# Splitting the attention value product into high and low float32r parts, with a re-laid head workspace, two-part scaling of x and an early Sqrt table load

A Trainium2 kernel in raw Bass, reviewed for correctness before it was run.

## The reference

~~~python
import jax, jax.numpy as jnp
from jax import lax
import numpy as np
D_MODEL = 2048
BATCH = 1
SEQ = 512
DEPTH = 1
PLE_DIM = 256
ATTN_HEADS = 8
HEAD_DIM = 128
ATTN_WIDTH = ATTN_HEADS * HEAD_DIM
MOBA_BLOCK = 256
MOBA_TOPK = 3
QUERY_CHUNK = 16
LRU_WIDTH = 1024
LRU_BLOCKS = 8
LRU_BLOCK_DIM = LRU_WIDTH // LRU_BLOCKS
CONV_WIDTH = 4
LRU_C = 8.0
EPS = 1e-6
NEG = -1e30
IN_SPLITS = (ATTN_WIDTH, ATTN_WIDTH, ATTN_WIDTH, ATTN_WIDTH, LRU_WIDTH, LRU_WIDTH, D_MODEL, D_MODEL)
D_IN = sum(IN_SPLITS)
kernel_name = "moba_rglru_gated_hybrid"
def rms_norm(x, g):
    xf = x.astype(jnp.float32)
    y = xf * lax.rsqrt(jnp.mean(xf * xf, axis=-1, keepdims=True) + EPS)
    return (y * g.astype(jnp.float32)).astype(x.dtype)
def moba_attention(q, k, v):
    B, S, H, Dh = q.shape
    nblk = -(-S // MOBA_BLOCK)
    S_pad = nblk * MOBA_BLOCK
    pad = ((0, 0), (0, S_pad - S), (0, 0), (0, 0))
    q, k, v = [jnp.pad(t, pad).transpose(0, 2, 1, 3) for t in (q, k, v)]
    kb = k.reshape(B, H, nblk, MOBA_BLOCK, Dh)
    vb = v.reshape(B, H, nblk, MOBA_BLOCK, Dh)
    k_mean = jnp.mean(kb.astype(jnp.float32), axis=3)
    gate = jnp.einsum('bhsd,bhnd->bhsn', q.astype(jnp.float32), k_mean)
    qblk = jnp.arange(S_pad) // MOBA_BLOCK
    past = jnp.arange(nblk)[None, :] < qblk[:, None]
    gate = jnp.where(past, gate, NEG)
    n_sel = min(MOBA_TOPK, max(nblk - 1, 1))
    _, sel = lax.top_k(gate, n_sel)
    sel_valid = sel < qblk[:, None]
    n_chunk = S_pad // QUERY_CHUNK
    def to_chunks(t):
        return jnp.moveaxis(t.reshape(B, H, n_chunk, QUERY_CHUNK, *t.shape[3:]), 2, 0)
    starts = jnp.arange(n_chunk, dtype=jnp.int32) * QUERY_CHUNK
    scale = Dh ** -0.5
    gather = jax.vmap(jax.vmap(lambda blocks, idx: blocks[idx]))
    def chunk_fn(args):
        qc, sc, vc, start = args
        cblk = start // MOBA_BLOCK
        k_own = lax.dynamic_index_in_dim(kb, cblk, axis=2, keepdims=False)
        v_own = lax.dynamic_index_in_dim(vb, cblk, axis=2, keepdims=False)
        k_sel = gather(kb, sc)
        v_sel = gather(vb, sc)
        s_own = jnp.einsum('bhqd,bhld->bhql', qc, k_own, preferred_element_type=jnp.float32) * scale
        qpos = start + jnp.arange(QUERY_CHUNK)
        kpos = cblk * MOBA_BLOCK + jnp.arange(MOBA_BLOCK)
        s_own = jnp.where(kpos[None, :] <= qpos[:, None], s_own, NEG)
        s_sel = jnp.einsum('bhqd,bhqkld->bhqkl', qc, k_sel, preferred_element_type=jnp.float32) * scale
        s_sel = jnp.where(vc[..., None], s_sel, NEG)
        s = jnp.concatenate([s_own, s_sel.reshape(B, H, QUERY_CHUNK, n_sel * MOBA_BLOCK)], axis=-1)
        pr = jax.nn.softmax(s, axis=-1).astype(v.dtype)
        p_own = pr[..., :MOBA_BLOCK]
        p_sel = pr[..., MOBA_BLOCK:].reshape(B, H, QUERY_CHUNK, n_sel, MOBA_BLOCK)
        return (jnp.einsum('bhql,bhld->bhqd', p_own, v_own)
                + jnp.einsum('bhqkl,bhqkld->bhqd', p_sel, v_sel))
    out = lax.map(chunk_fn, (to_chunks(q), to_chunks(sel), to_chunks(sel_valid), starts))
    out = jnp.moveaxis(out, 0, 2).reshape(B, H, S_pad, Dh)[:, :, :S]
    return out.transpose(0, 2, 1, 3)
def causal_depthwise_conv(x, w, b):
    y = lax.conv_general_dilated(x, w[:, None, :], window_strides=(1,),
                                 padding=[(CONV_WIDTH - 1, 0)],
                                 dimension_numbers=('NWC', 'WIO', 'NWC'),
                                 feature_group_count=x.shape[-1])
    return y + b
def rg_lru(x, w_r, b_r, w_i, b_i, lam):
    B, S, W = x.shape
    xb = x.reshape(B, S, LRU_BLOCKS, LRU_BLOCK_DIM)
    r = jax.nn.sigmoid(jnp.einsum('bsnd,nde->bsne', xb, w_r).reshape(B, S, W) + b_r)
    i = jax.nn.sigmoid(jnp.einsum('bsnd,nde->bsne', xb, w_i).reshape(B, S, W) + b_i)
    log_a = -LRU_C * r.astype(jnp.float32) * jax.nn.softplus(-lam.astype(jnp.float32))
    a = jnp.exp(log_a)
    mult = jnp.sqrt(-jnp.expm1(2.0 * log_a))
    u = mult * (i * x).astype(jnp.float32)
    def combine(left, right):
        a1, b1 = left
        a2, b2 = right
        return a1 * a2, a2 * b1 + b2
    _, h = lax.associative_scan(combine, (a, u), axis=1)
    return h.astype(x.dtype)
def setup_inputs(seed: int = 0) -> dict:
    key = jax.random.key(seed)
    ks = jax.random.split(key, 20)
    n = jax.random.normal
    f32 = jnp.float32
    u = jax.random.uniform(ks[11], (DEPTH, LRU_WIDTH), f32, 0.9, 0.999)
    s = u ** (1.0 / LRU_C)
    lru_lambda = jnp.log(s) - jnp.log1p(-s)
    return {
        "x": n(ks[0], (BATCH, SEQ, D_MODEL), f32),
        "p": n(ks[1], (DEPTH, BATCH, SEQ, PLE_DIM), f32),
        "norm_g": 1.0 + 0.02 * n(ks[2], (DEPTH, D_MODEL), f32),
        "w_in": n(ks[3], (DEPTH, D_MODEL, D_IN), f32) * D_MODEL ** -0.5,
        "q_norm_g": 1.0 + 0.02 * n(ks[4], (DEPTH, HEAD_DIM), f32),
        "k_norm_g": 1.0 + 0.02 * n(ks[5], (DEPTH, HEAD_DIM), f32),
        "conv_w": n(ks[6], (DEPTH, CONV_WIDTH, LRU_WIDTH), f32) * CONV_WIDTH ** -0.5,
        "conv_b": 0.01 * n(ks[7], (DEPTH, LRU_WIDTH), f32),
        "lru_wr": n(ks[8], (DEPTH, LRU_BLOCKS, LRU_BLOCK_DIM, LRU_BLOCK_DIM), f32) * LRU_BLOCK_DIM ** -0.5,
        "lru_br": 0.01 * n(ks[9], (DEPTH, LRU_WIDTH), f32),
        "lru_wi": n(ks[10], (DEPTH, LRU_BLOCKS, LRU_BLOCK_DIM, LRU_BLOCK_DIM), f32) * LRU_BLOCK_DIM ** -0.5,
        "lru_bi": 0.01 * n(ks[12], (DEPTH, LRU_WIDTH), f32),
        "lru_lambda": lru_lambda,
        "w_up_attn": n(ks[13], (DEPTH, ATTN_WIDTH, D_MODEL), f32) * ATTN_WIDTH ** -0.5,
        "w_up_lru": n(ks[14], (DEPTH, LRU_WIDTH, D_MODEL), f32) * LRU_WIDTH ** -0.5,
        "w_out": n(ks[15], (DEPTH, D_MODEL, D_MODEL), f32) * D_MODEL ** -0.5,
        "ple_norm_g": 1.0 + 0.02 * n(ks[16], (DEPTH, D_MODEL), f32),
        "w_ple_gate": n(ks[17], (DEPTH, D_MODEL, D_MODEL), f32) * D_MODEL ** -0.5,
        "b_ple_gate": 0.01 * n(ks[18], (DEPTH, D_MODEL), f32),
        "w_ple": n(ks[19], (DEPTH, PLE_DIM, D_MODEL), f32) * PLE_DIM ** -0.5,
    }
def reference(x, p, norm_g, w_in, q_norm_g, k_norm_g, conv_w, conv_b, lru_wr, lru_br,
              lru_wi, lru_bi, lru_lambda, w_up_attn, w_up_lru, w_out, ple_norm_g,
              w_ple_gate, b_ple_gate, w_ple):
    B, S, _ = x.shape
    split_points = [int(v) for v in np.cumsum(IN_SPLITS)[:-1]]
    for l in range(DEPTH):
        h = rms_norm(x, norm_g[l])
        proj = jnp.einsum('bsd,de->bse', h, w_in[l])
        q, k, v, g_attn, xr, g_lru, m_attn, m_lru = jnp.split(proj, split_points, axis=-1)
        q = rms_norm(q.reshape(B, S, ATTN_HEADS, HEAD_DIM), q_norm_g[l])
        k = rms_norm(k.reshape(B, S, ATTN_HEADS, HEAD_DIM), k_norm_g[l])
        v = v.reshape(B, S, ATTN_HEADS, HEAD_DIM)
        ya = moba_attention(q, k, v).reshape(B, S, ATTN_WIDTH) * jax.nn.silu(g_attn)
        xr = causal_depthwise_conv(xr, conv_w[l], conv_b[l])
        yb = rg_lru(xr, lru_wr[l], lru_br[l], lru_wi[l], lru_bi[l], lru_lambda[l]) * jax.nn.silu(g_lru)
        ua = jnp.einsum('bse,ed->bsd', ya, w_up_attn[l])
        ub = jnp.einsum('bse,ed->bsd', yb, w_up_lru[l])
        merged = jax.nn.sigmoid(m_attn) * ua + jax.nn.sigmoid(m_lru) * ub
        x = x + jnp.einsum('bsd,de->bse', merged, w_out[l])
        pg = jax.nn.sigmoid(jnp.einsum('bsd,de->bse', rms_norm(x, ple_norm_g[l]), w_ple_gate[l]) + b_ple_gate[l])
        x = x + jnp.einsum('bsk,kd->bsd', p[l], w_ple[l]) * pg
    return x
_drawn_inputs = setup_inputs
def setup_inputs(seed=0):
    import zlib
    import numpy as np
    out = dict(_drawn_inputs(seed))
    spreads = {}
    factors = {'norm_g': 8.0,
     'q_norm_g': 8.0,
     'k_norm_g': 8.0,
     'conv_b': 14.285,
     'lru_br': 64.0,
     'lru_bi': 64.0,
     'ple_norm_g': 64.0,
     'b_ple_gate': 64.0,
     'p': 3.145,
     'w_ple_gate': 4.711,
     'w_ple': 3.149}
    for name, (base, spread) in spreads.items():
        noise = np.random.default_rng([zlib.crc32(name.encode()), seed]).standard_normal(out[name].shape)
        drawn = base * np.exp(spread * noise) if base else spread * noise
        out[name] = __import__('jax').numpy.asarray(drawn.astype(out[name].dtype))
    for name, factor in factors.items():
        out[name] = (out[name] * factor).astype(out[name].dtype)
    return out
~~~

## The kernel before

This version passed the check below.

Parts that the change does not touch are left out, as marked.

~~~python
from contextlib import ExitStack
import concourse.bass as bass
from concourse import mybir
F32 = mybir.dt.float32
F32R = mybir.dt.float32r
BF16 = mybir.dt.bfloat16
ALU = mybir.AluOpType
ACT = mybir.ActivationFunctionType
AX_X = mybir.AxisListType.X
P = 128
SEQ = 512
TT = SEQ // P
DM = 2048
KC = DM // P
HEADS = 8
WIDTH = HEADS * P
PLE = 256
PC = PLE // P
CONV = 4
LRU_C = 8.0
EPS = 1e-6
NEG = -1e30
TINY = 2.0 ** -116
SCALE = float(P) ** -0.5
SLAB = 1024
STAGES = 4
SPLITS = 2
HALF = SLAB // P
PAIR = SLAB // SEQ
COLG = DM // SEQ
OFF_Q, OFF_K, OFF_V, OFF_GA, OFF_XR, OFF_GL = (i * WIDTH for i in range(6))
OFF_MA = 6 * WIDTH
OFF_ML = OFF_MA + DM
PARTS = (OFF_K, OFF_Q, OFF_V, OFF_XR, OFF_GA, OFF_GL)
A_SLABS = 2 * len(PARTS)
B_SLABS = 6
C_SLABS = KC // PAIR
# ... lines 38 to 41 left out
MERGED_PAIRS = (range(0, 2), range(2, 4), range(4, KC // 2))
END = D0 + COLG * C_SLABS
HROWS = 8
R_NORM = HEADS * HROWS
R_PLE = R_NORM + KC
R_QG = R_PLE + KC
R_KG = R_QG + 1
ROWS = R_KG + 1
H_CB, H_BR, H_BI, H_LAM, H_PC, H_NC = 4, 5, 6, 7, 8, 9
HCOLS = 10
ATANH = [1.0 / n for n in range(17, 1, -2)]
def layer(nc, x, p, norm_g, w_in, q_norm_g, k_norm_g, conv_w, conv_b, lru_wr, lru_br, lru_wi, lru_bi,
          lru_lambda, w_up_attn, w_up_lru, w_out, ple_norm_g, w_ple_gate, b_ple_gate, w_ple, out):
    ctx = ExitStack()
    with ctx:
        def sb(name, shape, dt=F32, stack=ctx):
            return stack.enter_context(nc.sbuf_tensor(name, shape, dt))
        def sem(name):
            return ctx.enter_context(nc.semaphore(name))
# ... lines 61 to 96 left out
        with ExitStack() as early:
            xc_hi = sb("xc_hi", [P, SEQ], F32R, early)[:, :]
        sq_junk = sb("sq_junk", [P, SEQ])
        pT_hi = sb("pT_hi", [P, PC, SEQ], F32R)
        pT_lo = sb("pT_lo", [P, PC, SEQ], F32R)
        q_hi, q_lo, k_hi, k_lo = pT_hi[:, 0, :], pT_lo[:, 0, :], pT_hi[:, 1, :], pT_lo[:, 1, :]
        y_hi = sb("y_hi", [P, 2 * HEADS, SEQ], F32R)
        y_lo = sb("y_lo", [P, 2 * HEADS, SEQ], F32R)
        x1T_hi, x1T_lo = y_hi, y_lo
        WIDE = TT * DM
        with ExitStack() as early:
            sq_hi = sb("sq_hi", [P, SEQ], F32R, early)[:, :]
            sq_lo = sb("sq_lo", [P, SEQ], F32R, early)[:, :]
        area = sb("area", [P, WIDE + 3 * SLAB])
        wide = area[:, 0:WIDE].rearrange("p (t n) -> p t n", t=TT)
        merged = area[:, 0:WIDE].rearrange("p (f n) -> p f n", f=KC)
        extra = area[:, WIDE:WIDE + 3 * SLAB]
        junk = extra[:, 0:DM]
        gate_a, gate_l, term_a, term_l = (extra[:, i * SEQ:(i + 1) * SEQ] for i in range(4))
        x1_new = extra[:, 0:TT * SEQ].rearrange("p (t n) -> p t n", t=TT)
        gated = x1_new
        p_raw = extra[:, TT * SEQ:TT * SEQ + TT * PLE].rearrange("p (t n) -> p t n", t=TT)
        taken = [0]
        def cut(n):
            taken[0] += n
            assert taken[0] <= WIDE + 3 * SLAB
            return area[:, taken[0] - n:taken[0]]
        sqT, sq_raw, kT, qT, vT, v_rows = (cut(SEQ) for _ in range(6))
        k_rms = vT
        y_new = qT
        probs = [cut((t + 1) * P) for t in range(TT)]
        probsT = cut(TT * SEQ).rearrange("p (j n) -> p j n", j=TT)
        xr_pad = cut(SEQ + 4)
        xc, ga_s, r_s, i_s, a_s, m_s, h_s, gl_s = (cut(SEQ) for _ in range(8))
        a2_s, u_s = r_s, i_s
        with ExitStack() as early:
            act_hi = sb("act_hi", [P, KC, SEQ], F32R, early)
            act_lo = sb("act_lo", [P, KC, SEQ], F32R, early)
        ple = sb("ple", [P, TT, DM])
        b_gate = sb("b_gate", [P, DM])
        end_pad = sb("end_pad", [P, 2 * KC * SEQ - TT * DM - DM])
        bank = [ctx.enter_context(nc.psum_tensor(f"bank{i}", [P, SEQ], F32)) for i in range(8)]
        x_banks = bank[2:6]
# ... lines 140 to 149 left out
        zero_ready = sem("zero_ready")
        par_loaded = sem("par_loaded")
        par_turned = sem("par_turned")
        cols_ready = sem("cols_ready")
        prep = sem("prep")
        consts_b = sem("consts_b")
        lam_exp = sem("lam_exp")
        head_par_ready = sem("head_par_ready")
        x_loaded = [sem(f"x_loaded{t}") for t in range(TT)]
        x_sq = sem("x_sq")
        x_root = sem("x_root")
        x_inv = sem("x_inv")
        x_scaled = sem("x_scaled")
        x_turned = sem("x_turned")
        act_hi_ready = sem("act_hi_ready")
        act_lo_ready = sem("act_lo_ready")
        evac = [sem("evac0"), sem("evac1")]
        k_squared = sem("k_squared")
        k_root = sem("k_root")
# ... lines 169 to 173 left out
        q_hi_ready = sem("q_hi_ready")
        q_split = sem("q_split")
        k_sq_step = sem("k_sq_step")
        q_squared = sem("q_squared")
        q_summed = sem("q_summed")
        q_root = sem("q_root")
        q_inv = sem("q_inv")
        q_scale_ready = sem("q_scale_ready")
        v_turned = sem("v_turned")
        v_ready = sem("v_ready")
        scores_ready = sem("scores_ready")
        max_ready = sem("max_ready")
        bias_ready = sem("bias_ready")
        exp_ready = sem("exp_ready")
        rsum_ready = sem("rsum_ready")
        probs_ready = sem("probs_ready")
        probs_turned = sem("probs_turned")
        probsT_ready = sem("probsT_ready")
        pv_ready = sem("pv_ready")
        ya_ready = sem("ya_ready")
        ya_hi = sem("ya_hi")
        pad_ready = sem("pad_ready")
        hp_ready = sem("hp_ready")
        gates_loaded = sem("gates_loaded")
        conv_step = sem("conv_step")
        wg_hi_ready = sem("wg_hi_ready")
        wg_split = sem("wg_split")
# ... lines 201 to 259 left out
        def _(sp_eng):
            def load(slot, free_at, src, chunks):
                sp_eng.wait_ge(slab_split, free_at)
                sp_eng.sem_inc(slab_asked, 1)
                sp_eng.dma_start(slab_view(stage, slot, chunks), src).then_inc(loaded[slot], 16)
            def k_rows(w, r0, n):
                return w[r0 * P:(r0 + n) * P, :].rearrange("(c p) n -> p c n", p=P)
            def load_x(t):
                sp_eng.dma_start(wide[:, t, :], x[0, t * P:(t + 1) * P, :]).then_inc(x_loaded[t], 16)
            load_x(0)
            for r, v in ((R_PLE, ple_norm_g), (R_NORM, norm_g)):
# ... lines 271 to 309 left out
            def store(t, c):
                part = bass.ds(c * SEQ - SEQ, SEQ)
                sp_eng.dma_start(out[0, t * P:(t + 1) * P, part], wide[:, t, part]).then_inc(stored, 16)
            gate_loads(0)
            with sp_eng.Fori(1, COLG) as c:
# ... lines 315 to 326 left out
        def _(pool):
# ... lines 328 to 343 left out
            with pool.Fori(0, HEADS) as h:
                pool.wait_ge(q_summed, h + 1)
                pool.wait_ge(evac[0], h * 3 + 2)
                pool.tensor_tensor(sq_raw, kT, kT, ALU.mult)
                pool.tensor_tensor(sq_hi, kT, kT, ALU.mult).then_inc(k_sq_step, 1)
                pool.wait_ge(k_sq_step, h + 1)
                pool.tensor_tensor(sq_lo, sq_raw, sq_hi.bitcast(F32), ALU.subtract).then_inc(k_squared, 1)
                pool.wait_ge(gates_loaded, h * 32 + 32)
                pool.wait_ge(gates_turned, h + 1)
# ... lines 353 to 361 left out
                pool.wait_ge(k_spread, h + 1)
                pool.tensor_tensor(sqT, qT, qT, ALU.mult).then_inc(q_squared, 1)
                q_gain = cols[:, R_QG:R_QG + 1].broadcast_to([P, SEQ])
                pool.tensor_tensor(sq_raw, qT, q_gain, ALU.mult)
                pool.tensor_tensor(q_hi, qT, q_gain, ALU.mult).then_inc(q_hi_ready, 1)
                pool.wait_ge(q_hi_ready, h + 1)
                pool.tensor_tensor(q_lo, sq_raw, q_hi.bitcast(F32), ALU.subtract).then_inc(q_split, 1)
                pool.wait_ge(k_hi_ready, h + 1)
                pool.tensor_tensor(k_lo, kT, k_hi.bitcast(F32), ALU.subtract).then_inc(k_lo_ready, 1)
                pool.wait_ge(conv_step, h * CONV + CONV)
                pool.tensor_tensor(xc_hi, xc, ones[:, :].broadcast_to([P, SEQ]), ALU.mult).then_inc(xc_hi_ready, 1)
                pool.wait_ge(xc_hi_ready, h + 1)
                pool.tensor_tensor(xc_lo[:, :], xc, xc_hi.bitcast(F32), ALU.subtract).then_inc(xc_split, 1)
            with pool.Fori(0, KC) as f:
                pool.wait_ge(tl_ready, f + 3)
                pool.tensor_tensor(merged[:, bass.ds(f, 1), :].rearrange("p a n -> p (a n)"), term_a, term_l, ALU.add)\
                    .then_inc(merged_ready, 1)
            with pool.Fori(0, COLG) as c:
                pool.wait_ge(x1_added, c * TT + TT)
                pool.tensor_copy(wide[:, :, bass.ds(c * SEQ, SEQ)], x1_new).then_inc(x1_kept, 1)
            def gate_tile(c, t):
                pool.wait_ge(sig_ready, c * TT + (t + 1))
# ... lines 384 to 386 left out
                pool.tensor_tensor(wide[:, t, bass.ds(c * SEQ, SEQ)], gated[:, t, :],
                                   wide[:, t, bass.ds(c * SEQ, SEQ)], ALU.add).then_inc(out_ready, 1)
            with pool.Fori(0, COLG - 1) as c:
                for t in range(TT):
# ... lines 391 to 394 left out
        def _(pe):
            def product(dst, a_hi, a_lo, b_hi, b_lo, first, last):
                pe.matmul(dst, a_hi, b_hi, start=first, stop=False)
                pe.matmul(dst, a_hi, b_lo, start=False, stop=False)
                return pe.matmul(dst, a_lo, b_hi, start=False, stop=last)
            def column_slab(dst, slot, x_hi, x_lo, k0, first, last):
                for c in range(HALF):
                    mm = product(dst, slab_view(w_hi, slot, HALF)[:, c, :], slab_view(w_lo, slot, HALF)[:, c, :],
                                 x_hi[:, k0 + c, :], x_lo[:, k0 + c, :], first and c == 0, last and c == HALF - 1)
                mm.then_inc(slab_used, 1)
            def row_slab(dsts, slot, x_hi, x_lo, k0, first, last, free=None, done=None):
                for t in range(TT):
                    tok = slice(t * P, (t + 1) * P)
                    if free is not None:
                        free(t)
                    for c in range(PAIR):
                        mm = product(dsts[t][:, :], x_hi[:, k0 + c, tok], x_lo[:, k0 + c, tok],
                                     slab_view(w_hi, slot, PAIR)[:, c, :], slab_view(w_lo, slot, PAIR)[:, c, :],
                                     first and c == 0, last and c == PAIR - 1)
                    if done is not None and t < TT - 1:
                        mm.then_inc(done, 1)
                mm.then_inc(slab_used, 1)
            pe.wait_ge(const_ready, 1)
            def turn_x(c, t):
                return pe.transpose(x_banks[c % 4][:, t * P:(t + 1) * P], wide[:, t, c * P:(c + 1) * P], ident[:, :])
            for t in range(TT):
                pe.wait_ge(x_scaled, t + 1)
                for c in range(4):
                    mm = turn_x(c, t)
                    if t == TT - 1:
                        mm.then_inc(x_turned, 1)
                if t == 1:
                    pe.wait_ge(par_loaded, 16 * 9)
                    pe.transpose(bank[7][:, 0:ROWS], rows[0:ROWS, :], ident[0:ROWS, 0:ROWS]).then_inc(par_turned, 1)
            for c in range(KC):
                pe.wait_ge(act_lo_ready, c + 1)
                if c + 4 < KC:
                    for t in range(TT):
                        mm = turn_x(c + 4, t)
                    mm.then_inc(x_turned, 1)
                slot = c // HALF
                if c % HALF == 0:
                    pe.wait_ge(slab_split, slot + 1 + STAGES)
                mm = product(main[0][:, :], slab_view(w_hi, slot, HALF)[:, c % HALF, :],
                             slab_view(w_lo, slot, HALF)[:, c % HALF, :], act_hi[:, c, :], act_lo[:, c, :],
                             c == 0, c == KC - 1)
                if c % HALF == HALF - 1:
                    mm.then_inc(slab_used, 1)
            def head(h, s0):
                for s in range(s0, A_SLABS):
# ... lines 445 to 449 left out
                    if s == 2:
                        pe.wait_ge(k_squared, h + 1)
                        pe.matmul(kb_i[:, :], ones_r[:, :], sq_hi, start=True, stop=False)
                        pe.matmul(kb_i[:, :], ones_r[:, :], sq_lo, start=False, stop=True).then_inc(k_spread, 1)
                    if s == 4:
                        pe.wait_ge(q_squared, h + 1)
                        for t in range(TT):
                            mm = pe.matmul(turn[0][:, t:t + 1], sqT[:, t * P:(t + 1) * P], ones[:, 0:1],
                                           start=True, stop=True)
                        mm.then_inc(q_summed, 1)
                    if s in (5, 7):
                        if s == 5:
                            pe.wait_ge(q_split, h + 1)
                            pe.wait_ge(k_lo_ready, h + 1)
                        else:
                            pe.wait_ge(probs_ready, h * TT + 2)
                            for t in range(2):
                                for b in range(t + 1):
                                    mm = pe.transpose(turn[0][:, (t + b) * P:(t + b + 1) * P],
                                                      probs[t][:, b * P:(b + 1) * P], ident[:, :])
                            mm.then_inc(probs_turned, 1)
                        for t in range(2):
                            q0 = (s - 5 + t) * P
# ... lines 473 to 476 left out
                    if s == 6:
                        pe.wait_ge(evac[0], h * 3 + 3)
                        for t in range(TT):
                            mm = pe.transpose(turn[1][:, t * P:(t + 1) * P], vT[:, t * P:(t + 1) * P], ident[:, :])
                        mm.then_inc(v_turned, 1)
                    if s == 9:
                        pe.wait_ge(wg_split, h + 2)
# ... lines 484 to 487 left out
                        pe.wait_ge(probs_ready, h * TT + TT)
                        pe.wait_ge(probsT_ready, h * TT + 2)
                        pe.wait_ge(v_ready, h + 1)
                        for t in range(2, TT):
                            for b in range(t + 1):
                                mm = pe.transpose(turn[t - 2][:, b * P:(b + 1) * P],
                                                  probs[t][:, b * P:(b + 1) * P], ident[:, :])
                        mm.then_inc(probs_turned, 1)
                    if s == 10:
                        pe.wait_ge(i_ready, h + 1)
                        pe.wait_ge(probsT_ready, h * TT + TT)
                        for b in range(TT):
                            mm = pe.matmul(pv_r[:, b * P:SEQ], v_rows[:, b * P:(b + 1) * P], probsT[:, b, b * P:SEQ],
                                           start=(b == 0), stop=(b == TT - 1))
                        mm.then_inc(pv_ready, 1)
            pe.wait_ge(consts_b, 1)
            head(0, 2)
            with pe.Fori(1, HEADS) as h:
                head(h, 0)
            pe.wait_ge(ya_ready, HEADS)
            with pe.Fori(0, KC // 2) as j:
                for u in range(2):
                    for s in range(B_SLABS):
# ... lines 511 to 523 left out
            def turn_x1(c, banks):
                for i in range(TT):
                    for t in range(TT):
                        mm = pe.transpose(banks[i][:, t * P:(t + 1) * P], x1_new[:, t, i * P:(i + 1) * P], ident[:, :])
                    mm.then_inc(x1_turned, 1)
            def turn_p():
                pe.wait_ge(p_loaded, 16)
                for c in range(PC):
                    for t in range(TT):
                        mm = pe.transpose(bank[4 + c][:, t * P:(t + 1) * P], p_raw[:, t, c * P:(c + 1) * P], ident[:, :])
                mm.then_inc(p_turned, 1)
            def out_group(c, first):
                for s in range(C_SLABS):
# ... lines 537 to 539 left out
                    row_slab(bank[0:4], s % SPLITS, act_hi, act_lo, s * PAIR, s == 0, s == C_SLABS - 1,
                             free=(lambda t: pe.wait_ge(x1_added, c * TT + (t + 1 - TT))) if s == 0 and not first else None,
                             done=x1_tile if s == C_SLABS - 1 else None)
                    if s == 1 and first:
# ... lines 544 to 565 left out
            with pe.Fori(0, COLG) as c:
                for s in range(C_SLABS):
                    pe.wait_ge(slab_split, c * C_SLABS + (D0 + s + 1 + STAGES))
                    row_slab(bank[0:4], s % SPLITS, x1T_hi, x1T_lo, s * PAIR, s == 0, s == C_SLABS - 1,
                             free=(lambda t: pe.wait_ge(z_ready, c * TT + (t + 1))) if s == 0 else None,
                             done=z_tile if s == C_SLABS - 1 else None)
        @block.scalar
        def _(act):
            def split_hi(slot, split, staged, free_at):
                act.wait_ge(loaded[slot], staged)
                if free_at is not None:
                    act.wait_ge(slab_used, free_at)
                act.copy(w_hi[:, split, :], stage[:, slot, :]).then_inc(hi_ready, 1)
            act.dma_start(rows[0:CONV * HEADS, :], conv_w[0].rearrange("k (h d) -> (k h) d", d=P)).then_inc(par_loaded, 16)
            for k, v in ((H_CB, conv_b), (H_BR, lru_br), (H_BI, lru_bi), (H_LAM, lru_lambda)):
                act.dma_start(rows[k * HEADS:(k + 1) * HEADS, :], v[0].rearrange("(h d) -> h d", d=P))\
                    .then_inc(par_loaded, 16)
            act.wait_ge(const_ready, 1)
            for t in range(TT):
                act.wait_ge(x_loaded[t], 16)
                if t:
                    act.wait_ge(x_sq, t)
                act.activation(junk, wide[:, t, :], ACT.Square, accum_out=x_ss[:, t:t + 1]).then_inc(x_sq, 1)
                act.wait_ge(x_sq, t + 1)
                act.activation(x_std[:, t:t + 1], x_ss[:, t:t + 1], ACT.Sqrt, scale=1.0 / DM, bias=eps[:, :])\
                    .then_inc(x_root, 1)
            split_hi(0, 0, loads_of(0), None)
            act.wait_ge(cols_ready, 1)
            for c in range(KC):
# ... lines 595 to 601 left out
            with act.Fori(0, HEADS) as h:
                for s in range(A_SLABS):
# ... lines 604 to 609 left out
                    if s == 4:
                        act.wait_ge(q_summed, h + 2)
                        act.activation(q_std[:, :], turn[0][:, 0:TT], ACT.Sqrt, scale=1.0 / P, bias=eps[:, :])\
                            .then_inc(q_root, 1)
                        act.wait_ge(k_normed, h + 1)
                        act.copy(k_hi, kT).then_inc(k_hi_ready, 1)
                    if s == 5:
                        act.wait_ge(slab_used, h * A_SLABS + 6)
                        act.copy(vT, main[0][:, :]).then_inc(evac[0], 1)
                    if s in (5, 7):
                        if s == 7:
                            act.wait_ge(probs_turned, h * 2 + 1)
                            act.copy(probsT[:, 0, 0:P], turn[0][:, 0:P]).then_inc(probsT_ready, 1)
                            act.copy(probsT[:, 0:2, P:2 * P], turn[0][:, P:3 * P].rearrange("p (b n) -> p b n", b=2))\
                                .then_inc(probsT_ready, 1)
                        act.wait_ge(bias_ready, h * 2 + (s - 3) // 2)
                        for t in range(s - 5, s - 3):
                            act.activation(probs[t], score[t % 2][:, 0:(t + 1) * P], ACT.Exp, bias=exp_bias[:, t:t + 1],
                                           scale=q_scale[:, t:t + 1], accum_out=exp_sum[:, t:t + 1]).then_inc(exp_ready, 1)
                    if s == 6:
                        act.wait_ge(v_turned, h + 1)
                        act.copy(v_rows, turn[1][:, :]).then_inc(v_ready, 1)
                    if s == 9:
                        act.wait_ge(probs_turned, h * 2 + 2)
                        for t in range(2, TT):
                            act.copy(probsT[:, 0:t + 1, t * P:(t + 1) * P],
                                     turn[t - 2][:, 0:(t + 1) * P].rearrange("p (b n) -> p b n", b=t + 1))\
                                .then_inc(probsT_ready, 1)
                        act.wait_ge(gates_turned, h + 2)
                        act.wait_ge(hp_ready, h + 1)
                        act.activation(r_s, pv_r[:, :], ACT.Sigmoid, bias=hp[:, H_BR:H_BR + 1]).then_inc(r_ready, 1)
                        act.activation(i_s, kb_i[:, :], ACT.Sigmoid, bias=hp[:, H_BI:H_BI + 1]).then_inc(i_ready, 1)
                        act.wait_ge(slab_used, h * A_SLABS + 10)
                        act.activation(ga_s, main[0][:, :], ACT.Sigmoid).then_inc(ga_sig, 1)
                        act.wait_ge(r_ready, h + 1)
                        act.activation(a_s, r_s, ACT.Exp, scale=hp[:, H_NC:H_NC + 1]).then_inc(a_ready, 1)
                        act.activation(m_s, r_s, ACT.Tanh, scale=hp[:, H_PC:H_PC + 1]).then_inc(th_ready, 1)
                    if s == 10:
                        act.wait_ge(m2_ready, h + 1)
                        act.activation(m_s, m_s, ACT.Sqrt, bias=tiny[:, :]).then_inc(m_ready, 1)
                        act.wait_ge(ya_ready, h + 1)
                        act.copy(y_hi[:, bass.ds(h, 1), :].rearrange("p a n -> p (a n)"), y_new).then_inc(ya_hi, 1)
                    if s == 11:
                        act.wait_ge(slab_used, h * A_SLABS + 12)
                        act.activation(gl_s, main[1][:, :], ACT.Sigmoid).then_inc(gl_sig, 1)
                        act.wait_ge(yb_ready, h + 1)
                        act.copy(y_hi[:, bass.ds(h + HEADS, 1), :].rearrange("p a n -> p (a n)"), y_new).then_inc(yb_hi, 1)
            def split_merged_hi(pairs):
                for i in pairs:
                    act.wait_ge(merged_ready, 2 * i + 3)
                    act.copy(act_hi[:, 2 * i:2 * i + 2, :], merged[:, 2 * i:2 * i + 2, :]).then_inc(mg_hi, 1)
            def pair(j, last):
                for u in range(2):
# ... lines 663 to 687 left out
            def turned_hi(c, banks):
                for i in range(TT):
                    act.wait_ge(x1_turned, c * TT + (i + 1 - TT))
                    act.copy(gain[:, i:i + 1], cols[:, bass.ds(c * TT + (R_PLE - TT + i), 1)]).then_inc(gain_ready, 1)
                    act.wait_ge(gain_ready, c * TT + (i + 1 - TT))
                    act.activation(x1T_hi[:, bass.ds(c * TT + (i - TT), 1), :].rearrange("p a n -> p (a n)"),
                                   banks[i][:, :], ACT.Identity, scale=gain[:, i:i + 1]).then_inc(x1T_hi_ready, 1)
            def out_slots(c, first):
                for s in range(C_SLABS):
# ... lines 697 to 699 left out
                    if s == 0 and first:
                        act.wait_ge(mg_lo, KC // 2)
                        for t in range(TT):
                            act.dma_start(wide[:, t, :], x[0, t * P:(t + 1) * P, :]).then_inc(x_back, 16)
                    if s == 1 and first:
                        act.wait_ge(p_turned, 1)
                        for i in range(PC):
                            act.copy(pT_hi[:, i, :], bank[4 + i][:, :]).then_inc(p_hi, 1)
                    if s == 1 and not first:
                        turned_hi(c, bank[4:8])
# ... lines 710 to 715 left out
            for c in range(COLG):
# ... lines 717 to 719 left out
                for t in range(0, TT, 2):
                    act.copy(ple[:, t, c * SEQ:(c + 1) * SEQ], banks[t][:, :]).then_inc(ple_kept_even, 1)
                if c == 0:
                    turned_hi(COLG, bank[0:4])
# ... lines 724 to 739 left out
        def _(dve):
# ... lines 741 to 756 left out
            dve.sem_inc(tl_ready, 2)
            dve.sem_inc(merged_ready, 1)
            dve.sem_inc(x1T_lo_ready, 1)
            lam = cols[:, H_LAM * HEADS:(H_LAM + 1) * HEADS]
            neg, mag, z, den, s_, s2 = (sp[:, i, :] for i in range(6))
            for t in range(TT):
                dve.wait_ge(x_root, t + 1)
                dve.reciprocal(x_rstd[:, t:t + 1], x_std[:, t:t + 1]).then_inc(x_inv, 1)
                dve.wait_ge(x_inv, t + 1)
                dve.tensor_scalar(wide[:, t, :], wide[:, t, :], x_rstd[:, t:t + 1], None, ALU.mult).then_inc(x_scaled, 1)
                if t == 2:
                    dve.wait_ge(par_turned, 1)
                    chain(dve.tensor_copy(cols[:, :], bank[7][:, 0:ROWS]))
                    chain(dve.tensor_scalar(neg, lam, -1.0, None, ALU.mult))
                    dve.tensor_tensor(mag, lam, neg, ALU.max).then_inc(cols_ready, 1)
            split_lo(0, 0, 1)
            for c in range(KC):
                dve.wait_ge(act_hi_ready, c + 1)
                dve.scalar_tensor_tensor(out=act_lo[:, c, :], in0=x_banks[c % 4][:, :],
                                         scalar=cols[:, R_NORM + c:R_NORM + c + 1],
                                         in1=act_hi[:, c, :].bitcast(F32), op0=ALU.mult, op1=ALU.subtract)\
                    .then_inc(act_lo_ready, 1)
                if c == 3:
# ... lines 780 to 787 left out
                if c == 8:
                    chain(dve.tensor_scalar(den, s2, ATANH[0], None, ALU.mult))
                if 8 <= c < 7 + len(ATANH):
                    chain(dve.scalar_tensor_tensor(out=den, in0=den, scalar=ATANH[c - 7], in1=s2,
                                                   op0=ALU.add, op1=ALU.mult))
            chain(dve.scalar_tensor_tensor(out=den, in0=den, scalar=1.0, in1=s_, op0=ALU.add, op1=ALU.mult))
            chain(dve.tensor_scalar(den, den, 2.0, None, ALU.mult))
            chain(dve.scalar_tensor_tensor(out=den, in0=neg, scalar=0.0, in1=den, op0=ALU.max, op1=ALU.add))
            chain(dve.tensor_copy(head_par[:, :, 0:HROWS], cols[:, 0:HEADS * HROWS].rearrange("p (c h) -> p h c", h=HEADS)))
            chain(dve.tensor_scalar(head_par[:, :, H_PC], den, LRU_C, None, ALU.mult))
            dve.tensor_scalar(head_par[:, :, H_NC], den, -LRU_C, None, ALU.mult).then_inc(head_par_ready, 1)
            with dve.Fori(0, HEADS) as h:
                for s in range(A_SLABS):
                    g = s + 2
                    if s == 1:
                        dve.wait_ge(slab_used, h * A_SLABS + 2)
                        dve.tensor_copy(kT, main[0][:, :]).then_inc(evac[0], 1)
                    split_lo(g % STAGES, g % SPLITS, h * A_SLABS + (g + 1))
                    if s == 2:
                        dve.wait_ge(k_root, h + 1)
                        dve.reciprocal(k_rms, k_rms).then_inc(k_inv, 1)
# ... lines 809 to 811 left out
                    if s == 3:
                        dve.wait_ge(slab_used, h * A_SLABS + 4)
                        dve.tensor_copy(qT, main[1][:, :]).then_inc(evac[1], 1)
                    if s == 4:
                        dve.wait_ge(q_root, h + 1)
                        dve.reciprocal(q_rstd[:, :], q_std[:, :]).then_inc(q_inv, 1)
                        dve.wait_ge(q_inv, h + 1)
                        dve.tensor_scalar(q_scale[:, :], q_rstd[:, :], SCALE, None, ALU.mult).then_inc(q_scale_ready, 1)
                    if s == 7:
                        dve.wait_ge(slab_used, h * A_SLABS + 8)
                        dve.tensor_copy(xr_pad[:, 4:4 + SEQ], main[1][:, :]).then_inc(evac[1], 1)
                    if s in (5, 7):
                        t0 = s - 5
                        for t in range(t0, t0 + 2):
                            dve.wait_ge(scores_ready, h * TT + (t + 1))
                            ins = dve.tensor_reduce(neg_max[:, t:t + 1], score[t % 2][:, 0:(t + 1) * P], AX_X, ALU.max,
                                                    negate=True)
                        ins.then_inc(max_ready, 1)
                        dve.wait_ge(max_ready, h * 2 + (t0 // 2 + 1))
                        dve.wait_ge(q_scale_ready, h + 1)
                        dve.tensor_tensor(exp_bias[:, t0:t0 + 2], neg_max[:, t0:t0 + 2], q_scale[:, t0:t0 + 2], ALU.mult)\
# ... lines 833 to 843 left out
                    if s in (6, 8):
                        t0 = s - 6
                        dve.wait_ge(exp_ready, h * TT + (t0 + 2))
                        dve.reciprocal(exp_rsum[:, t0:t0 + 2], exp_sum[:, t0:t0 + 2]).then_inc(rsum_ready, 1)
                        dve.wait_ge(rsum_ready, h * 2 + (t0 // 2 + 1))
                        for t in range(t0, t0 + 2):
                            dve.tensor_scalar(probs[t], probs[t], exp_rsum[:, t:t + 1], None, ALU.mult)\
                                .then_inc(probs_ready, 1)
                    if s == 9:
                        dve.wait_ge(ga_sig, h + 1)
                        dve.tensor_tensor(ga_s, ga_s, main[0][:, :], ALU.mult).then_inc(evac[0], 1)
                        dve.wait_ge(i_ready, h + 1)
                        dve.tensor_tensor(u_s, i_s, xc, ALU.mult).then_inc(ix_ready, 1)
                        dve.wait_ge(th_ready, h + 1)
                        dve.tensor_tensor(a2_s, a_s, a_s, ALU.mult).then_inc(a2_ready, 1)
                        dve.wait_ge(a2_ready, h + 1)
                        dve.scalar_tensor_tensor(out=m_s, in0=a2_s, scalar=1.0, in1=m_s, op0=ALU.add, op1=ALU.mult)\
                            .then_inc(m2_ready, 1)
                    if s == 10:
                        dve.wait_ge(evac[0], h * 3 + 4)
                        dve.wait_ge(pv_ready, h + 1)
                        dve.tensor_tensor(y_new, ga_s, pv_r[:, :], ALU.mult).then_inc(ya_ready, 1)
                        dve.wait_ge(ya_hi, h + 1)
                        dve.tensor_tensor(y_lo[:, bass.ds(h, 1), :].rearrange("p a n -> p (a n)"), y_new,
                                          y_hi[:, bass.ds(h, 1), :].rearrange("p a n -> p (a n)").bitcast(F32),
                                          ALU.subtract).then_inc(y_ready, 1)
                        dve.wait_ge(m_ready, h + 1)
                        dve.wait_ge(ix_ready, h + 1)
# ... lines 872 to 874 left out
                    if s == 11:
# ... lines 876 to 882 left out
                        dve.tensor_tensor(y_lo[:, bass.ds(h + HEADS, 1), :].rearrange("p a n -> p (a n)"), y_new,
                                          y_hi[:, bass.ds(h + HEADS, 1), :].rearrange("p a n -> p (a n)").bitcast(F32),
                                          ALU.subtract).then_inc(y_ready, 1)
            def split_merged_lo(pairs):
                for i in pairs:
                    dve.wait_ge(mg_hi, i + 1)
                    dve.tensor_tensor(act_lo[:, 2 * i:2 * i + 2, :], merged[:, 2 * i:2 * i + 2, :],
                                      act_hi[:, 2 * i:2 * i + 2, :].bitcast(F32), ALU.subtract).then_inc(mg_lo, 1)
            def pair(j, last):
                for u in range(2):
# ... lines 893 to 910 left out
            def turned_lo(c, banks):
                for i in range(TT):
                    dve.wait_ge(x1T_hi_ready, c * TT + (i + 1 - TT))
                    chunk = bass.ds(c * TT + (i - TT), 1)
                    dve.scalar_tensor_tensor(out=x1T_lo[:, chunk, :].rearrange("p a n -> p (a n)"), in0=banks[i][:, :],
                                             scalar=gain[:, i:i + 1],
                                             in1=x1T_hi[:, chunk, :].rearrange("p a n -> p (a n)").bitcast(F32),
                                             op0=ALU.mult, op1=ALU.subtract).then_inc(x1T_lo_ready, 1)
            def out_slots(c, first):
                for s in range(C_SLABS):
# ... lines 921 to 986 left out
            for i, t in enumerate((2, 3)):
                dve.wait_ge(sig_ready, (COLG - 1) * TT + t + 1)
                dve.tensor_tensor(gated[:, t, :], gated[:, t, :], ple[:, t, part], ALU.mult).then_inc(end_gated, 1)
                dve.wait_ge(end_gated, i + 1)
                dve.tensor_tensor(wide[:, t, part], gated[:, t, :], wide[:, t, part], ALU.add).then_inc(end_ready, 1)
_INS = ["x", "p", "norm_g", "w_in", "q_norm_g", "k_norm_g", "conv_w", "conv_b", "lru_wr", "lru_br", "lru_wi", "lru_bi",
        "lru_lambda", "w_up_attn", "w_up_lru", "w_out", "ple_norm_g", "w_ple_gate", "b_ple_gate", "w_ple"]
def kernel(**inputs):
# ... lines 995 to 1000 left out
    for name in _INS:
        a = _np.ascontiguousarray(inputs[name])
        arrays[f"in_{name}"] = a
        args.append(nc.dram_tensor(f"in_{name}", a.shape, _mybir.dt.from_np(a.dtype), kind="ExternalInput").ap())
    args.append(nc.dram_tensor("out_0", inputs["x"].shape, _mybir.dt.float32, kind="ExternalOutput").ap())
# ... lines 1006 to 1009 left out
~~~

## The change

The probabilities-times-values product moves from plain fp32 matmuls to the three-term float32r product used elsewhere in the kernel. ScalarE writes the high halves `v_hi` and `probsT_hi` from PSUM, and VectorE subtracts to form `v_lo` and `probsT_lo`. To need no extra SBUF, the low halves reuse head buffers that are dead by then: `sqT` for V, and `sq_raw`, `kT`, `vT`, `qT` for the probabilities. The prologue also scales each x tile in two pieces so that the first transposes start earlier, and it loads the Sqrt table while x is still arriving.

~~~diff
--- before.py
+++ after.py
@@ -105,9 +105,14 @@
         x1T_hi, x1T_lo = y_hi, y_lo
         WIDE = TT * DM
         with ExitStack() as early:
             sq_hi = sb("sq_hi", [P, SEQ], F32R, early)[:, :]
-            sq_lo = sb("sq_lo", [P, SEQ], F32R, early)[:, :]
+            v_lo = sq_hi
+            v_hi = sb("v_hi", [P, SEQ], F32R, early)[:, :]
+            probsT_hi = sb("probsT_hi", [P, TT, SEQ], F32R, early)
+            with ExitStack() as earlier:
+                sq_lo = sb("sq_lo", [P, SEQ], F32R, earlier)[:, :]
+            probsT_lo = sb("probsT_lo", [P, TT, SEQ], F32R, early)
         area = sb("area", [P, WIDE + 3 * SLAB])
         wide = area[:, 0:WIDE].rearrange("p (t n) -> p t n", t=TT)
         merged = area[:, 0:WIDE].rearrange("p (f n) -> p f n", f=KC)
         extra = area[:, WIDE:WIDE + 3 * SLAB]
@@ -120,13 +125,14 @@
         def cut(n):
             taken[0] += n
             assert taken[0] <= WIDE + 3 * SLAB
             return area[:, taken[0] - n:taken[0]]
-        sqT, sq_raw, kT, qT, vT, v_rows = (cut(SEQ) for _ in range(6))
+        sqT = cut(SEQ)
+        cut(SEQ + TT * SEQ)
+        sq_raw, kT, vT, qT = (cut(SEQ) for _ in range(TT))
         k_rms = vT
         y_new = qT
         probs = [cut((t + 1) * P) for t in range(TT)]
-        probsT = cut(TT * SEQ).rearrange("p (j n) -> p j n", j=TT)
         xr_pad = cut(SEQ + 4)
         xc, ga_s, r_s, i_s, a_s, m_s, h_s, gl_s = (cut(SEQ) for _ in range(8))
         a2_s, u_s = r_s, i_s
         with ExitStack() as early:
@@ -155,8 +161,9 @@
         consts_b = sem("consts_b")
         lam_exp = sem("lam_exp")
         head_par_ready = sem("head_par_ready")
         x_loaded = [sem(f"x_loaded{t}") for t in range(TT)]
+        root_table = sem("root_table")
         x_sq = sem("x_sq")
         x_root = sem("x_root")
         x_inv = sem("x_inv")
         x_scaled = sem("x_scaled")
@@ -179,16 +186,18 @@
         q_root = sem("q_root")
         q_inv = sem("q_inv")
         q_scale_ready = sem("q_scale_ready")
         v_turned = sem("v_turned")
+        v_hi_ready = sem("v_hi_ready")
         v_ready = sem("v_ready")
         scores_ready = sem("scores_ready")
         max_ready = sem("max_ready")
         bias_ready = sem("bias_ready")
         exp_ready = sem("exp_ready")
         rsum_ready = sem("rsum_ready")
         probs_ready = sem("probs_ready")
         probs_turned = sem("probs_turned")
+        probsT_hi_ready = sem("probsT_hi_ready")
         probsT_ready = sem("probsT_ready")
         pv_ready = sem("pv_ready")
         ya_ready = sem("ya_ready")
         ya_hi = sem("ya_hi")
@@ -417,9 +426,9 @@
             pe.wait_ge(const_ready, 1)
             def turn_x(c, t):
                 return pe.transpose(x_banks[c % 4][:, t * P:(t + 1) * P], wide[:, t, c * P:(c + 1) * P], ident[:, :])
             for t in range(TT):
-                pe.wait_ge(x_scaled, t + 1)
+                pe.wait_ge(x_scaled, 2 * t + 1)
                 for c in range(4):
                     mm = turn_x(c, t)
                     if t == TT - 1:
                         mm.then_inc(x_turned, 1)
@@ -427,8 +436,10 @@
                     pe.wait_ge(par_loaded, 16 * 9)
                     pe.transpose(bank[7][:, 0:ROWS], rows[0:ROWS, :], ident[0:ROWS, 0:ROWS]).then_inc(par_turned, 1)
             for c in range(KC):
                 pe.wait_ge(act_lo_ready, c + 1)
+                if c == 0:
+                    pe.wait_ge(x_scaled, 2 * TT)
                 if c + 4 < KC:
                     for t in range(TT):
                         mm = turn_x(c + 4, t)
                     mm.then_inc(x_turned, 1)
@@ -496,10 +507,10 @@
                     if s == 10:
                         pe.wait_ge(i_ready, h + 1)
                         pe.wait_ge(probsT_ready, h * TT + TT)
                         for b in range(TT):
-                            mm = pe.matmul(pv_r[:, b * P:SEQ], v_rows[:, b * P:(b + 1) * P], probsT[:, b, b * P:SEQ],
-                                           start=(b == 0), stop=(b == TT - 1))
+                            mm = product(pv_r[:, b * P:SEQ], v_hi[:, b * P:(b + 1) * P], v_lo[:, b * P:(b + 1) * P],
+                                         probsT_hi[:, b, b * P:SEQ], probsT_lo[:, b, b * P:SEQ], b == 0, b == TT - 1)
                         mm.then_inc(pv_ready, 1)
             pe.wait_ge(consts_b, 1)
             head(0, 2)
             with pe.Fori(1, HEADS) as h:
@@ -580,8 +591,10 @@
             for k, v in ((H_CB, conv_b), (H_BR, lru_br), (H_BI, lru_bi), (H_LAM, lru_lambda)):
                 act.dma_start(rows[k * HEADS:(k + 1) * HEADS, :], v[0].rearrange("(h d) -> h d", d=P))\
                     .then_inc(par_loaded, 16)
             act.wait_ge(const_ready, 1)
+            act.activation(x_std[:, 0:1], eps[:, :], ACT.Sqrt).then_inc(root_table, 1)
+            act.wait_ge(root_table, 1)
             for t in range(TT):
                 act.wait_ge(x_loaded[t], 16)
                 if t:
                     act.wait_ge(x_sq, t)
@@ -618,24 +631,24 @@
                         act.copy(vT, main[0][:, :]).then_inc(evac[0], 1)
                     if s in (5, 7):
                         if s == 7:
                             act.wait_ge(probs_turned, h * 2 + 1)
-                            act.copy(probsT[:, 0, 0:P], turn[0][:, 0:P]).then_inc(probsT_ready, 1)
-                            act.copy(probsT[:, 0:2, P:2 * P], turn[0][:, P:3 * P].rearrange("p (b n) -> p b n", b=2))\
-                                .then_inc(probsT_ready, 1)
+                            act.copy(probsT_hi[:, 0, 0:P], turn[0][:, 0:P]).then_inc(probsT_hi_ready, 1)
+                            act.copy(probsT_hi[:, 0:2, P:2 * P], turn[0][:, P:3 * P].rearrange("p (b n) -> p b n", b=2))\
+                                .then_inc(probsT_hi_ready, 1)
                         act.wait_ge(bias_ready, h * 2 + (s - 3) // 2)
                         for t in range(s - 5, s - 3):
                             act.activation(probs[t], score[t % 2][:, 0:(t + 1) * P], ACT.Exp, bias=exp_bias[:, t:t + 1],
                                            scale=q_scale[:, t:t + 1], accum_out=exp_sum[:, t:t + 1]).then_inc(exp_ready, 1)
                     if s == 6:
                         act.wait_ge(v_turned, h + 1)
-                        act.copy(v_rows, turn[1][:, :]).then_inc(v_ready, 1)
+                        act.copy(v_hi, turn[1][:, :]).then_inc(v_hi_ready, 1)
                     if s == 9:
                         act.wait_ge(probs_turned, h * 2 + 2)
                         for t in range(2, TT):
-                            act.copy(probsT[:, 0:t + 1, t * P:(t + 1) * P],
+                            act.copy(probsT_hi[:, 0:t + 1, t * P:(t + 1) * P],
                                      turn[t - 2][:, 0:(t + 1) * P].rearrange("p (b n) -> p b n", b=t + 1))\
-                                .then_inc(probsT_ready, 1)
+                                .then_inc(probsT_hi_ready, 1)
                         act.wait_ge(gates_turned, h + 2)
                         act.wait_ge(hp_ready, h + 1)
                         act.activation(r_s, pv_r[:, :], ACT.Sigmoid, bias=hp[:, H_BR:H_BR + 1]).then_inc(r_ready, 1)
                         act.activation(i_s, kb_i[:, :], ACT.Sigmoid, bias=hp[:, H_BI:H_BI + 1]).then_inc(i_ready, 1)
@@ -762,9 +775,11 @@
             for t in range(TT):
                 dve.wait_ge(x_root, t + 1)
                 dve.reciprocal(x_rstd[:, t:t + 1], x_std[:, t:t + 1]).then_inc(x_inv, 1)
                 dve.wait_ge(x_inv, t + 1)
-                dve.tensor_scalar(wide[:, t, :], wide[:, t, :], x_rstd[:, t:t + 1], None, ALU.mult).then_inc(x_scaled, 1)
+                for part in (slice(0, SEQ), slice(SEQ, DM)):
+                    dve.tensor_scalar(wide[:, t, part], wide[:, t, part], x_rstd[:, t:t + 1], None, ALU.mult)\
+                        .then_inc(x_scaled, 1)
                 if t == 2:
                     dve.wait_ge(par_turned, 1)
                     chain(dve.tensor_copy(cols[:, :], bank[7][:, 0:ROWS]))
                     chain(dve.tensor_scalar(neg, lam, -1.0, None, ALU.mult))
@@ -795,8 +810,13 @@
             chain(dve.scalar_tensor_tensor(out=den, in0=neg, scalar=0.0, in1=den, op0=ALU.max, op1=ALU.add))
             chain(dve.tensor_copy(head_par[:, :, 0:HROWS], cols[:, 0:HEADS * HROWS].rearrange("p (c h) -> p h c", h=HEADS)))
             chain(dve.tensor_scalar(head_par[:, :, H_PC], den, LRU_C, None, ALU.mult))
             dve.tensor_scalar(head_par[:, :, H_NC], den, -LRU_C, None, ALU.mult).then_inc(head_par_ready, 1)
+            def probs_lo(h, t, src):
+                blocks = (slice(None), slice(0, t + 1), slice(t * P, (t + 1) * P))
+                dve.wait_ge(probsT_hi_ready, h * TT + (t + 1))
+                dve.tensor_tensor(probsT_lo[blocks], src.rearrange("p (b n) -> p b n", b=t + 1),
+                                  probsT_hi[blocks].bitcast(F32), ALU.subtract).then_inc(probsT_ready, 1)
             with dve.Fori(0, HEADS) as h:
                 for s in range(A_SLABS):
                     g = s + 2
                     if s == 1:
@@ -819,8 +839,13 @@
                         dve.tensor_scalar(q_scale[:, :], q_rstd[:, :], SCALE, None, ALU.mult).then_inc(q_scale_ready, 1)
                     if s == 7:
                         dve.wait_ge(slab_used, h * A_SLABS + 8)
                         dve.tensor_copy(xr_pad[:, 4:4 + SEQ], main[1][:, :]).then_inc(evac[1], 1)
+                        probs_lo(h, 0, turn[0][:, 0:P])
+                        probs_lo(h, 1, turn[0][:, P:3 * P])
+                    if s == 6:
+                        dve.wait_ge(v_hi_ready, h + 1)
+                        dve.tensor_tensor(v_lo, turn[1][:, :], v_hi.bitcast(F32), ALU.subtract).then_inc(v_ready, 1)
                     if s in (5, 7):
                         t0 = s - 5
                         for t in range(t0, t0 + 2):
                             dve.wait_ge(scores_ready, h * TT + (t + 1))
@@ -849,8 +874,10 @@
                         for t in range(t0, t0 + 2):
                             dve.tensor_scalar(probs[t], probs[t], exp_rsum[:, t:t + 1], None, ALU.mult)\
                                 .then_inc(probs_ready, 1)
                     if s == 9:
+                        for t in range(2, TT):
+                            probs_lo(h, t, turn[t - 2][:, 0:(t + 1) * P])
                         dve.wait_ge(ga_sig, h + 1)
                         dve.tensor_tensor(ga_s, ga_s, main[0][:, :], ALU.mult).then_inc(evac[0], 1)
                         dve.wait_ge(i_ready, h + 1)
                         dve.tensor_tensor(u_s, i_s, xc, ALU.mult).then_inc(ix_ready, 1)
~~~

## The check

The check is the build for the chip, then a run in the instruction-level simulator with its race detector on. The run must end, and the outputs must be finite and agree with the reference within bounds. The ways it can end:

A. it passes
B. a data race: two accesses to the same memory (SBUF, PSUM or DRAM) that nothing orders, a PSUM bank conflict among them
C. a semaphore race: a wait that different increments can meet, or an increment or clear that is not ordered with a wait and can change what the wait sees
D. deadlock or hang: instructions wait on each other for ever, whether the build finds the cycle, the simulator stops, or the run times out
E. NaN or inf turns up in an output or on the way
F. wrong values: finite, but they differ from the reference by more than the check allows
G. a read of memory that was never written or still holds another tile's data, or an access out of bounds
H. the build refuses the kernel: no space, an operand or instruction that the hardware rules do not allow, or a check of the builder such as low-precision accumulation
I. the chip stops the program with an error

## The review, before the run

**Least trusted: bank `turn[0]` at slot 7.** PE transposes the probabilities of tiles 0 and 1 into this one bank, at columns 0:128 and 128:384. ScalarE then issues two copies from it, `act.copy(probsT_hi[:, 0, 0:P], turn[0][:, 0:P])` and `act.copy(probsT_hi[:, 0:2, P:2 * P], ...)`. Each increments `probsT_hi_ready`.

VectorE runs `probs_lo(h, 0, turn[0][:, 0:P])` behind `dve.wait_ge(probsT_hi_ready, h * TT + (t + 1))`, which for t=0 is 4h+1. The first copy alone meets that wait. Nothing orders VectorE's read of columns 0:128 against ScalarE's second read at columns 128:384 of the same bank, on all 128 partitions.

The overlap is likely in time as well. VectorE evacuates `xr_pad` and then waits on exactly this increment, while ScalarE goes straight on to a 256-column copy.

The Trainium skill's PSUM page says ScalarE and VectorE may not be in one bank and quadrant together, reads against reads and disjoint columns included. The bytes are not corrupted by a write, so only a detector that enforces the bank rule reports it. Waiting for 4h+2 before tile 0 would close it.

Slot 9 does not have the problem: tiles 2 and 3 sit in `turn[0]` and `turn[1]`, and each VectorE read follows ScalarE's only copy from that bank. `v_lo` at slot 6 follows `v_hi_ready`, ScalarE's only read of `turn[1]` there.

**Workspace aliases.**
- In float columns of `area`, `sq_hi`/`v_lo`/`sqT` is 0:512, `v_hi` 512:1024 and `probsT_hi` 1024:3072. `probsT_lo` is 3072:5120, over `sq_raw`, `kT`, `vT`, `qT` in that order.
- The cuts total 11012 of 11264, and everything from `xr_pad` on keeps its offset.
- `probsT_lo` over `sq_raw` and `kT` at slot 7: PE waited for `q_split` and `k_lo_ready` at slot 5 before raising `probs_turned`. Safe.
- Over `vT` and `qT` at slot 9: the V transpose and the Pool reads of `qT` are finished. Safe.
- `y_new` is `qT`, written after `pv_ready`, when PE has read `probsT_lo`. Safe.
- `v_lo` over `sqT`: PE's q sums at slot 4 precede `v_turned`. Safe.
- Next head: `kT`, `sq_raw` and `sq_hi` are rewritten only after VectorE passed `pv_ready`; Pool follows through `evac[0]`. Safe.
- The later `merged` writes follow VectorE's progress past the last head. Safe.

**Counts.** `probsT_hi_ready` and `probsT_ready` gain four per head, in tile order, each from one engine. PE's waits at 4h+2 and 4h+4 therefore cover both readers before `turn[0]` and `turn[1]` are reused. `v_hi_ready` and `v_ready` gain one per head.

`x_scaled` reaches 8. A wait for 2t+1 covers columns 0:512, exactly the four chunks first transposed, and `2 * TT` covers the rest.

**Deadlock.** VectorE's new waits at slots 6, 7 and 9 depend on PE and ScalarE work of the same slot. PE's slab there was split two VectorE slots earlier. No cycle found.

**Reads and matmul.** Block j of both halves is written over columns j·128:512, the range PE reads. `product(..., b == 0, b == TT - 1)` starts once on the whole 512 columns and then accumulates. Each subtraction has one PSUM input. The float32r operands are written as float32r.

**Early Sqrt.** `root_table` orders the dummy write to `x_std[:, 0:1]` before the real one. `eps` relies on `const_ready`, as it did before.

**Numerics.** Dropping only low times low matches the other products.

Chances: A 0.36, B 0.55, C 0.01, D 0.02, E 0.01, F 0.02, G 0.01, H 0.02, I 0.00.

Forecast: B.

## The result

The version failed with a data race.

~~~text
PsumBankConflict: PSUM bank conflict (core 0): DVE READ(bank4) and the earlier Activation READ(bank4) both use PSUM bank 4, partitions 0-31, and nothing orders them: the earlier instruction is Activation instruction #50 and engine DVE is only synchronized with Activation instructions through #49. Two engines may not access one 2048-byte PSUM bank within the same 32-partition quadrant at the same time, reads included and whether or not their bytes overlap (here partitions 0-127 on Activation and 0-127 on DVE): the bank is one single-ported RAM per partition and the hardware does not arbitrate. On trn2 the NEFF runs to completion and NRT reports TRAINIUM_NC_ERROR_TYPE_PSUM_COLLISION (NRT_EXEC_COMPLETED_WITH_ERR, code 1004), a colliding read can return corrupted data and a colliding Activation or DVE write is mostly dropped; measured for every pairing of a PE write, an Activation read or write and a DVE read or write in one block, clean across quadrants and across banks. Order the two with a semaphore wait, or put them on different banks. (neuron-cc's scheduler fences such pairs, in a pass concourse does not run; Tile serializes the accesses to each PSUM bank.)
Prior Instruction I-2999 : ACT TensorCopy out=[dt.float32r@probsT_hi_set+128:[[2048, 128], [512, 2], [1, 128]]] in=[dt.float32@bank4_set+128:[[512, 128], [1, 256]]]  update:S[probsT_hi_ready]++1
Current Instruction I-3773 : DVE TensorTensor wait:S[probsT_hi_ready]>=R[DVE_tmp_3740] out=[dt.float32r@probsT_lo_set:[[2048, 128], [1, 128]]] in=[dt.float32@bank4_set:[[512, 128], [1, 128]], dt.float32@probsT_hi_set:[[2048, 128], [1, 128]]] op=AluOpType.subtract  update:S[probsT_ready]++1
~~~

## The repair

A later version passed the same check. Against the failing version:

~~~diff
--- before.py
+++ after.py
@@ -807,19 +807,19 @@
                                                    op0=ALU.add, op1=ALU.mult))
             chain(dve.scalar_tensor_tensor(out=den, in0=den, scalar=1.0, in1=s_, op0=ALU.add, op1=ALU.mult))
             chain(dve.tensor_scalar(den, den, 2.0, None, ALU.mult))
             chain(dve.scalar_tensor_tensor(out=den, in0=neg, scalar=0.0, in1=den, op0=ALU.max, op1=ALU.add))
             chain(dve.tensor_copy(head_par[:, :, 0:HROWS], cols[:, 0:HEADS * HROWS].rearrange("p (c h) -> p h c", h=HEADS)))
             chain(dve.tensor_scalar(head_par[:, :, H_PC], den, LRU_C, None, ALU.mult))
             dve.tensor_scalar(head_par[:, :, H_NC], den, -LRU_C, None, ALU.mult).then_inc(head_par_ready, 1)
             def probs_lo(h, t, src):
                 blocks = (slice(None), slice(0, t + 1), slice(t * P, (t + 1) * P))
-                dve.wait_ge(probsT_hi_ready, h * TT + (t + 1))
+                dve.wait_ge(probsT_hi_ready, h * TT + max(t + 1, 2))
                 dve.tensor_tensor(probsT_lo[blocks], src.rearrange("p (b n) -> p b n", b=t + 1),
                                   probsT_hi[blocks].bitcast(F32), ALU.subtract).then_inc(probsT_ready, 1)
             with dve.Fori(0, HEADS) as h:
                 for s in range(A_SLABS):
                     g = s + 2
                     if s == 1:
                         dve.wait_ge(slab_used, h * A_SLABS + 2)
                         dve.tensor_copy(kT, main[0][:, :]).then_inc(evac[0], 1)
                     split_lo(g % STAGES, g % SPLITS, h * A_SLABS + (g + 1))
~~~

## Why

At slot 7 PE transposes the probabilities of tiles 0 and 1 into one bank, `turn[0]`, at columns 0:128 and 128:384. The tool calls that bank 4. ScalarE takes them out with two instructions:

- `act.copy(probsT_hi[:, 0, 0:P], turn[0][:, 0:P])`
- `act.copy(probsT_hi[:, 0:2, P:2 * P], turn[0][:, P:3 * P]...)`

Each increments `probsT_hi_ready`. ScalarE is the only engine shown to increment it, four times per head. In head h the first copy brings the count to 4h+1 and the second to 4h+2.

The change gives the bank a second reader, VectorE, which subtracts the high half from the PSUM value. `probs_lo(h, 0, turn[0][:, 0:P])` waits at `dve.wait_ge(probsT_hi_ready, h * TT + (t + 1))`, which is 4h+1 for t = 0. The first copy alone meets that. VectorE may then read columns 0:128 while ScalarE's second copy is still reading columns 128:384 of the same bank. Both instructions cover partitions 0-127, so they share every quadrant.

The tool names exactly this pair. The prior instruction reads `bank4_set+128` over 256 columns into `probsT_hi_set+128`, which is the second copy. The current one reads `bank4_set` over 128 columns into `probsT_lo_set`, which is tile 0's subtraction. "Activation instruction #50" against "only synchronized with Activation instructions through #49" is that one missing increment.

As a data dependency the old wait was exact. Tile 0's subtraction needs only the first copy's bytes, and the second copy writes other columns of `probsT_hi`. What the count left out is that the bank, and not the columns, is the unit two engines must not access at the same time. In the printed code of the version before, only ScalarE reads this bank at slot 7, so its two copies needed no such order.

The repair changes one expression, to `h * TT + max(t + 1, 2)`. The waits become 4h+2, 4h+2, 4h+3 and 4h+4. Both slot 7 subtractions now follow the second copy's completion. This cures the fault, because a real semaphore order now separates the two readers. The cost is that tile 0's subtraction can no longer start ahead of the second copy.

Tiles 2 and 3 keep their waits. At slot 9 each has a bank of its own, `turn[t - 2]`, and VectorE waits for ScalarE's copy from that bank. PE's slot 9 transposes into these banks come after `pe.wait_ge(probsT_ready, h * TT + 2)`, so they follow both slot 7 subtractions.

The new buffer layout, the split scaling of x, the `root_table` activation, the `v_hi`/`v_lo` pair and the three-term product stand unchanged in the version that passed. None of them takes part in the conflict that the tool names.

The report does not say in which head the pair was found. It shows a missing order, not that the two reads overlapped in simulated time.

## On a chip

Yes, it could do harm: the Trainium skill's PSUM page measures ScalarE-read against VectorE-read in one bank and quadrant, disjoint columns included, as raising `PSUM_COLLISION`, with colliding reads mostly returning wrong data. If the two reads overlap in time, the run would be expected to end with status 1004, and `probsT_hi` or `probsT_lo` could hold wrong values. This rests on that page and on the tool message; this kernel was not run on a chip.

## The review in hindsight

The review named the fault and the letter. The deciding step was counting the wait for t = 0 as 4h+1, seeing that "The first copy alone meets that wait", and then asking what else ScalarE still had to do in the same bank. It also gave the right cure, a wait for 4h+2 before tile 0.

One sentence does not hold for a chip: "The bytes are not corrupted by a write, so only a detector that enforces the bank rule reports it." It leaves out that two reads can hurt each other. The PSUM rules say that the hardware raises an error for two colliding reads and that such reads mostly return wrong data. The detector therefore stands for a real hazard.

## What to carry to other kernels

When a second engine starts to read a PSUM bank, check that its reads are ordered, before or after, against every access the first engine makes to that bank and quadrant, not only after the instruction that produced its operand. Unordered reads by two engines count as a conflict there even when their columns are disjoint. Where one engine empties a bank in several instructions with an increment each, check that the other engine's wait counts the last of them.
